# A change to a kernel

A Trainium2 kernel in raw Bass. Each change is traced through the code before it is run; then its result is given, and at the end why.

## The inputs

From the reference program:

~~~python
D_MODEL = 1024
BATCH = 1
SEQ = 256
DEPTH = 2
N_Q_HEADS = 8
N_KV_HEADS = 2
HEAD_DIM = 128
Q_GROUP = N_Q_HEADS // N_KV_HEADS
ATTN_WIDTH = N_Q_HEADS * HEAD_DIM
KV_WIDTH = N_KV_HEADS * HEAD_DIM
ROPE_AXIS_DIM = HEAD_DIM // 2
ROPE_THETA = 10000.0
GRID_W = 64
Q_BLOCK = 128
LRU_WIDTH = D_MODEL
LRU_BLOCKS = 8
LRU_BLOCK_W = LRU_WIDTH // LRU_BLOCKS
CONV_WIDTH = 4
CONV_PAD_LEFT = 2
CONV_PAD_RIGHT = 1
LRU_C = 8.0
N_BRANCHES = 2
IN_WIDTH = ATTN_WIDTH + 2 * KV_WIDTH + 2 * LRU_WIDTH + N_BRANCHES * D_MODEL
D_FF = 2816
N_EXPERTS = 8
TOP_K = 2
EXPERT_FF = 3584
N_DENSE = (DEPTH + 1) // 2
N_MOE = DEPTH // 2
N_MOD = 6
NORM_EPS = 1e-6
MEM_LEN = 256
MLA_HEADS = 6
MLA_NOPE = 64
MLA_ROPE = 32
MLA_V = 64
MLA_Q_RANK = 256
MLA_KV_RANK = 128
DIFF_HEADS = 6
DIFF_HD = 32
MOBA_HEADS = 4
MOBA_HD = 64
MOBA_BLOCK = 256
MOBA_TOPK = 3
MOBA_Q_CHUNK = 32
CROSS_HEADS = 4
CROSS_HD = D_MODEL // CROSS_HEADS
D_FF_2 = 4 * D_MODEL
EPS = 1e-6
NEG = -1e30
C_Q = MLA_Q_RANK
def setup_inputs(seed=0):
    out = dict(first_inputs(seed))
    for name, value in second_inputs(seed + 1).items():
        if name != "x":
            out[name + "_2"] = value
    return out
def setup_inputs(seed=0):
    import zlib
    import numpy as np
    out = dict(_drawn_inputs(seed))
    spreads = {}
    factors = {'q_norm_gain': 7.28,
     'k_norm_gain': 8.0,
     'lru_b_a': 8.0,
     'lru_b_x': 7.102,
     'router_b': 5.774,
     'attn_norm_2': 3.421,
     'mla_q_norm_2': 8.0,
     'mla_kv_norm_2': 8.0,
     'diff_lambda_q1_2': 3.888,
     'diff_lambda_k1_2': 8.0,
     'diff_sub_norm_2': 5.497,
     'cross_norm_2': 8.0,
     'mem_norm_2': 8.0,
     'final_norm_2': 2.878}
    for name, (base, spread) in spreads.items():
        noise = np.random.default_rng([zlib.crc32(name.encode()), seed]).standard_normal(out[name].shape)
        drawn = base * np.exp(spread * noise) if base else spread * noise
        out[name] = __import__('jax').numpy.asarray(drawn.astype(out[name].dtype))
    for name, factor in factors.items():
        out[name] = (out[name] * factor).astype(out[name].dtype)
    return out
~~~

## The kernel

This version passes the check below. Parts that the changes do not touch are left out, as marked.

~~~python
from contextlib import ExitStack
import math
import numpy as np
import concourse.bass as bass
from concourse import mybir
F32 = mybir.dt.float32
F32R = mybir.dt.float32r
I32 = mybir.dt.int32
ACT = mybir.ActivationFunctionType
ALU = mybir.AluOpType
X = mybir.AxisListType.X
P = 128
T = 256
TT = T // P
D = 1024
KD = D // P
# ... lines 17 to 24 left out
FF, EXPERTS, EFF = 2816, 8, 3584
# ... lines 26 to 29 left out
TURNS = EXPERTS + EXTRA
# ... lines 31 to 138 left out
    cut = events.index(("piece", 3 * 2 * GROUPS - 5, "up", GROUPS - 1, 1)) + 1
# ... lines 140 to 164 left out
class Tiles:
    def __init__(self):
        self.value, self.who, self.nth, self.bank, self.rotation = {}, {}, {}, {}, []
# ... lines 168 to 180 left out
        for l in range(L):
# ... lines 182 to 218 left out
            self.transposes("tr2", l)
            if l == 0:
                for kind, j in ffn_steps():
                    if (kind, j) == ("out", FT // 2 - 1):
                        for i in range(2 * TT - 1):
                            self.add(("ffn_out_part", i), "acc")
                    self.add(("ffn" if kind == "in" else "ffn_out", j), "dve" if kind == "in" else "acc")
# ... lines 226 to 231 stand in the diff
            self.add(("pa_first", l, 0), "acc")
            for t in range(TT):
                self.add(("pa", l, t), "act")
            self.add(("dqk_first", l, 0), "acc")
            for j in range(3):
# ... lines 237 to 253 left out
            self.add(memory_steps(l)[0], "acc")
# ... lines 255 to 335 left out
                self.add(memory_steps(l)[fill_at(s)[0]], "acc")
# ... lines 337 to 340 left out
    def add(self, key, who):
        self.value[key] = len(self.value) + 1
        self.who[key] = who
        if who != "acc":
            self.bank[key] = len(self.rotation)
            self.rotation.append(key)
            self.count[who] += 1
            self.nth[key] = self.count[who]
# ... lines 349 to 419 left out
        self.first_half, self.slot, self.ready, self.before = [], [], [], []
# ... lines 421 to 457 left out
    def add(self, key, last_read):
        self.items.append(key)
        self.last_read.append(last_read)
# ... lines 461 to 475 left out
def program(nc, I, out):
    plan, stream = Tiles(), Stream()
    with ExitStack() as ctx:
        sems = {}
        def sem(name):
            if name not in sems:
                sems[name] = ctx.enter_context(nc.semaphore(name))
            return sems[name]
# ... lines 484 to 491 left out
        ps = ctx.enter_context(nc.psum_tensor("ps", [P, 8, 512], F32))
# ... lines 493 to 498 left out
            def cut(self, *shape):
                n = int(np.prod(shape))
                v = arena[:, self.pos:self.pos + n]
                self.pos += n
                assert self.pos <= self.end, "the arena is full"
                if len(shape) == 1:
                    return v
                names = "abcd"[:len(shape)]
                return v.rearrange(f"p ({' '.join(names)}) -> p {' '.join(names)}",
                                   **dict(zip(names, shape)))
# ... lines 509 to 556 left out
        sg_at = one.pos
        one.cut(2 * KD * T + 3 * HALF_LINE)
        pp_at = one.pos
# ... lines 560 to 564 left out
        ones_row = Region(one.pos, P).cut(P)[0:1]
# ... lines 566 to 591 left out
        to_slots = Region(rope1_at, TT * P).cut(TT, P)
        to_tokens_at = expert.pos
        to_tokens = expert.cut(T)
        slot_index = expert.cut(P)
        y_at = expert.pos
        y_slots = expert.cut(D)
        y_hi_at = expert.pos
        weighted = Region(y_hi_at, TT * P).cut(TT, P)
        expert.cut(512)
        route_at = expert.pos
        silu_moe, hidden_moe = expert.cut(512), expert.cut(512)
        hi_at = expert.pos
# ... lines 604 to 614 left out
        before_me, all_ones = (Region(y_at + i * P, P).cut(P) for i in range(2))
        gain_row = Region(TT * D, D).cut(D)
        rpp = Region(y_at + 2 * TT * P, 512)
        rw = rpp.cut(KD, EXPERTS)
        rb = rpp.cut(EXPERTS)
        comb = Region(small_at, 22).cut(TT, TURNS)
        place = Region(small_at + 22, 24).cut(TT, TURNS + 1)
        rsm_at = Region(small_at + 46, 114)
        lg, eq, cum, w1, w2, top = (rsm_at.cut(TT, EXPERTS) for _ in range(6))
# ... lines 624 to 630 stand in the diff
        row_sum, row_index = rpp.cut(2 * TT), rsm_at.cut(2 * TT).bitcast(I32)
        of_turn = rpp.cut(2 * TT + 1, EXTRA, EXPERTS)
        of_turn_sum = rpp.cut(2 * TT + 1, EXTRA)
        two = Region(free_at, free_size)
        mask = two.cut(TT, T)
        dist = two.cut(TT, T)
        rope2 = two.cut(2, TT, ROPE // 2)
        inv_freq = two.cut(ROPE // 2)
        pipe_at = two.pos
# ... lines 640 to 644 left out
        cross_at = two.pos
# ... lines 646 to 718 left out
        value = plan.value
        ready = [sem(f"slot{h // 2}_{h % 2}_landed") for h in range(2 * RING_B)]
        pe_done = sem("pe_done")
        emptied = {"act": sem("act_emptied"), "dve": sem("dve_emptied")}
# ... lines 723 to 727 left out
        def bank(key):
            return ps[:, 4 + plan.bank[key] % 4, :]
        def acc(t, c):
            return ps[:, 2 * t + c, :]
        def wait_emptied(eng, key):
            eng.wait_ge(emptied[plan.who[key]], plan.nth[key])
        def full(eng, key):
            eng.wait_ge(pe_done, value[key])
# ... lines 736 to 833 left out
        def of_turn_at(first, per_turn, e, back=0):
# ... lines 835 to 891 left out
        def _(sp):
            for t in range(TT):
                sp.dma_start(x[:, t], I["x"][0, t * P:(t + 1) * P, :]).then_inc(sem(f"x_landed_{t}"), 16)
            def load(n):
                if stream.items[n][0] == "hold":
                    return
                if stream.before[n]:
                    sp.wait_ge(pe_done, max(value[stream.last_read[b]] for b in stream.before[n]))
                for dst, src in source(stream.items[n]):
                    sp.dma_start(dst, src).then_inc(ready[stream.first_half[n]], 16)
# ... lines 902 to 905 left out
            def load_turn(turn, expert, first):
                for i in range(per_turn):
                    n = stream.before_experts + i
                    s = stream.slot[n]
                    if not first:
                        before = stream.last_read[stream.before[n + per_turn][-1]]
                        sp.wait_ge(pe_done, (value[before] - turn_steps) + turn * turn_steps)
# ... lines 913 to 918 left out
                    elif stream.before[n]:
                        sp.wait_ge(pe_done, max(value[stream.last_read[b]] for b in stream.before[n]))
# ... lines 921 to 924 left out
                    dst, src = expert_source(what, expert, g, slot_mem(s))
                    sp.dma_start(dst, src).then_inc(ready[2 * s], 16)
# ... lines 927 to 942 left out
            sp.wait_ge(pe_done, value["moe_up", TURNS - 1, GROUPS - 1])
# ... lines 944 to 952 left out
        def _(pool):
            chain = [0]
            def link(ins):
                chain[0] += 1
                ins.then_inc(sem("pool_chain"), 1)
                pool.wait_ge(sem("pool_chain"), chain[0])
            def load(dst, src, name):
                pool.dma_start(dst, src).then_inc(sem(name), 16)
# ... lines 961 to 968 left out
            pool.wait_ge(pe_done, value["mr", 0, *FIRST_MODS[3]])
            for i, name in enumerate(("rope_cos", "rope_sin")):
                load(rope1[:, i], I[name].rearrange("(t p) f -> p t f", p=P), "rope1_landed")
            for l in range(L):
# ... lines 973 to 986 left out
                if l == 0:
                    pool.wait_ge(pe_done, value["yl", 0, 3])
# ... lines 989 to 997 left out
            pool.memset(all_ones, 1.0).then_inc(sem("route_constants"), 1)
# ... lines 999 to 1013 left out
            pool.wait_ge(pe_done, value["moe_down", TURNS - 1, GROUPS - 1])
            load(mem_nat, I["mem_2"][0].rearrange("(t p) d -> p t d", p=P), "mem_landed")
            pool.wait_ge(emptied["dve"], plan.nth["last_scatter", 2 * TT - 1])
# ... lines 1017 to 1038 left out
        def _(pe):
            freed_seen = {}
            def open_bank(key):
                n = plan.bank[key]
                if n >= 4:
                    before = plan.rotation[n - 4]
                    who, nth = plan.who[before], plan.nth[before]
                    if freed_seen.get(who, 0) < nth:
                        pe.wait_ge(emptied[who], nth)
                        freed_seen[who] = nth
                return bank(key)
            def done(mm):
                mm.then_inc(pe_done, 1)
# ... lines 1052 to 1061 left out
            def hT_ready(name, l):
                wait_emptied(pe, (name, l, 2))
                wait_emptied(pe, (name, l, 3))
# ... lines 1065 to 1067 left out
            def turn(name, l, src, sem_name, before):
# ... lines 1069 to 1108 left out
            def mix_weights(l, n):
                pe.wait_ge(sem("mix_rest_ready"), MIX_PIECES * l + n + 1)
                at, raw, rest, hi = mix_piece(l, n)
# ... lines 1112 to 1166 left out
            def weights_2(l, n):
                pe.wait_ge(sem("rest_ready_2"), N_2 * l + n + 1)
                at, raw, rest, hi = piece_2(l, n)
# ... lines 1170 to 1356 left out
            for l in range(L):
# ... lines 1358 to 1411 left out
                pe.wait_ge(sem("lru_split_ready"), l + 1)
                for c in range(2):
                    mix_T("yl", l, c, (lru_hi, lru_lo))
                modulation(l, 12)
                mix_out(l, (merged_hi, merged_lo))
                keep_busy(open_bank(("tr2", l, 0)), 8)
# ... lines 1418 to 1424 stand in the diff
                            mm = pe.matmul(acc(t, c), act[:, t * P:(t + 1) * P], w[:, m, c * 512:(c + 1) * 512],
                                           start=first, stop=last)
                    return mm
                if l == 0:
                    for n, (kind, j) in enumerate(steps_ffn):
# ... lines 1430 to 1462 left out
                                        for q in range(3):
                                            mm = out_part(t, c, m, q)
                                    if (t, c) != BY_TILE[-1]:
                                        done(mm)
                        done(mm)
# ... lines 1468 to 1485 stand in the diff
            def open_at(key_of, e):
                before = plan.rotation[plan.bank[key_of(1)] - 4]
                who = plan.who[before]
                pe.wait_ge(emptied[who], (plan.nth[before] - turn_empties[who]) + e * turn_empties[who])
                return bank(key_of(1))
            def scatter(b, t, c, y_part):
                hot = to_tokens_hot[:, t * P:(t + 1) * P]
                pe.matmul(b, hot, y_part, start=True, stop=False)
                done(pe.matmul(b, hot, y_lo[:, c], start=False, stop=True))
            def first_gather():
                for half in range(2):
                    b = open_bank(("first_gather", half))
                    for i in range(4):
                        k = 4 * half + i
                        for t in range(TT):
                            mm = pe.matmul(b[:, i * P:(i + 1) * P], xn_moe[:, t, k * P:(k + 1) * P],
                                           to_slots[:, t], start=(t == 0), stop=(t == 1))
                    done(mm)
            def expert_part(events, e, back=0):
# ... lines 1505 to 1538 left out
                for kind, *at in events:
# ... lines 1540 to 1547 left out
                    elif kind == "turn":
                        g = at[0]
                        pe.wait_ge(emptied["dve"], nth_at(lambda i: ("moe_up", i, g), e, back))
# ... lines 1551 to 1568 left out
            def skipped(e):
                pe.wait_ge(pe_done, (value["moe_up", 0, GROUPS - 1] - turn_steps) + e * turn_steps)
                pe.sem_inc(pe_done, turn_steps)
            keep_busy(acc(0, 0), 2)
            pe.wait_ge(sem("to_slots_ready"), 1)
            first_gather()
            keep_busy(acc(1, 0), 7)
            for j in range(4):
                wait_emptied(pe, plan.rotation[plan.bank["first_gather", 0] + 1 - j])
# ... lines 1578 to 1580 left out
            pe.wait_ge(pe_done, value["moe_up", TURNS - 1, GROUPS - 1])
            pe.sem_inc(pe_done, 2)
# ... lines 1583 to 1593 left out
            for l in range(L):
# ... lines 1595 to 1644 left out
                for j in range(6):
                    b = open_bank(("tra", l, j))
                    src = qh if j < 3 else ka
# ... lines 1648 to 1746 left out
        def _(act):
            chain = [0]
            taken = [0]
            def link(ins):
                chain[0] += 1
                ins.then_inc(sem("act_chain"), 1)
                act.wait_ge(sem("act_chain"), chain[0])
            def empty(ins, key):
                taken[0] += 1
                assert plan.who[key] == "act" and plan.nth[key] == taken[0], key
                ins.then_inc(emptied["act"], 1)
# ... lines 1758 to 1794 left out
            def round_2(l, n):
                at, raw, rest, hi = piece_2(l, n)
                act.wait_ge(ready[stream.first_half[at]], stream.ready[at])
                act.wait_ge(pe_done, value[last_in_buffer_2(l, n)])
# ... lines 1799 to 1809 left out
            def copy_memory(l, step):
                key = memory_steps(l)[step]
                act.wait_ge(pe_done, value[key])
                if key[0] == "ck":
                    dst = ckT[:, 2 * key[2]:2 * key[2] + 2].rearrange("p i n -> p (i n)")
                else:
                    dst = cv[:, key[3], 0:512]
                f(dst, ps[:, step % 4, :], ACT.Copy).then_inc(sem("memory_copied"), 1)
            def attention(units, b, l, scale, beside=None):
                n = len(units)
                probs = probs1 if b == 1 else probs2
                for s in range(n + 3):
                    if beside and 2 <= s < 2 + KD:
                        beside(s - 2)
                    if s < n:
                        for half in range(2 if units[s][0] == "diff" else 1):
# ... lines 1826 to 1828 left out
                            if before in plan.probs_of and plan.probs_of[before][0:2] == (b, l):
                                act.wait_ge(pe_done, value[("PT", *plan.probs_of[before])])
                            src = scores2[k % 2] if b == 2 else bank(("S", b, l, s, half))
# ... lines 1832 to 1853 left out
                    if b == 2 and 0 <= s - 2 < n and s < n:
                        u = s - 2
                        src = full(act, ("PT", b, l, u))
                        k = plan.unit[b, l, u]
                        if u >= 2:
                            act.wait_ge(pe_done, value[out_key(b, l, u - 2)])
                        empty(f(probsT2[k % 2], src, ACT.Copy), ("PT", b, l, u))
            def load(dst, src, name):
                act.dma_start(dst, src).then_inc(sem(name), 16)
# ... lines 1863 to 1866 left out
            for l in range(L):
                for name, at, n in (("conv_w", CW, 32), ("conv_b", CB, 8), ("lru_b_a", BA, 16),
                                    ("lru_b_x", BX, 16), ("lru_lambda", LAM, 16)):
                    v = I[name][l]
                    src = (v.rearrange("(k p) -> k p", p=P) if len(v.shape) == 1
# ... lines 1872 to 1887 left out
            def copy_rows(key):
                nth = all_mods.index(key)
                b = full(act, ("mr", *key))
                if nth:
                    act.wait_ge(pe_done, value[("mf", *all_mods[nth - 1])])
# ... lines 1893 to 1901 left out
            for l in range(L):
                if l:
                    deviation_of_sum(xn, BY_TILE)
                def round_piece(n):
                    at, raw, rest, hi = mix_piece(l, n)
                    act.wait_ge(ready[stream.first_half[at]], stream.ready[at])
                    if n >= HI_MIX:
                        act.wait_ge(pe_done, value[mix_done_key(l, n - HI_MIX)])
# ... lines 1910 to 1945 left out
                act.wait_ge(emptied["act"], taken[0])
# ... lines 1947 to 1962 left out
                act.wait_ge(emptied["act"], taken[0])
# ... lines 1964 to 1968 left out
                def lru_gates(d):
# ... lines 1970 to 1977 left out
                    act.wait_ge(emptied["act"], taken[0])
# ... lines 1979 to 2014 left out
                act.wait_ge(pe_done, value["O", 1, l, HEADS - 1])
# ... lines 2016 to 2065 left out
                def round_weights(n):
                    items, halves = ffn_piece(n)
                    act.wait_ge(pe_done, ffn_value(n - 2) if n >= 2 else value["wo", 0, TT - 1] if n else value["yl", 0, 3])
# ... lines 2069 to 2073 left out
                def round_hidden(j):
                    act.wait_ge(emptied["dve"], plan.nth["ffn", j])
                    if j >= 4:
                        act.wait_ge(pe_done, value["ffn_out", (j - 4) // 2])
# ... lines 2078 to 2084 left out
                else:
                    for j in (0, 2):
# ... lines 2087 to 2092 left out
                        for n in (j, j + 1):
                            wait_emptied(act, ("tr2", l, n))
# ... lines 2095 to 2097 left out
                    for n, (kind, j) in enumerate(steps_ffn):
                        if n + 2 < len(steps_ffn):
                            round_weights(n + 2)
                        if kind == "in":
                            b = full(act, ("ffn", j))
                            if j >= 4:
                                act.wait_ge(emptied["dve"], plan.nth["ffn", j - 4])
# ... lines 2105 to 2110 left out
            f(gap[:, 4:8], gap[:, 0:4], ACT.Sigmoid).then_inc(sem("top_weights"), 1)
            scale, shift = modc[:, 1, 3 * KD:4 * KD], modc[:, 1, 2 * KD:3 * KD]
            def round_y(c, dst):
                act.wait_ge(sem("y_gated"), 2 * (TURNS - 1) + c + 1)
                f(dst, y_slots[:, c * 512:(c + 1) * 512], ACT.Copy).then_inc(sem("y_rounded"), 1)
            def evict_tokens(b, gathered):
                act.wait_ge(pe_done, gathered)
# ... lines 2118 to 2120 left out
                ins.then_inc(emptied["act"], 1)
# ... lines 2122 to 2124 left out
            def round_weights_of(p, e):
# ... lines 2126 to 2129 left out
                act.wait_ge(pe_done, piece_done(p - HI_BUFFERS, e))
                f(weights_hi[:, p % HI_BUFFERS], piece_cols(slot_mem(s), p), ACT.Copy)\
                    .then_inc(sem("moe_rounded"), 1)
            def round_last_hidden(e, half):
                if half == 0:
                    act.wait_ge(pe_done, step_at(lambda i: ("moe_T", i, GROUPS - 1), e, 1))
                else:
                    act.wait_ge(pe_done, step_at(lambda i: ("moe_down", i, GROUPS - 2), e, 1))
# ... lines 2138 to 2140 left out
            def expert_head(e):
                for kind, *at in moe_head:
                    if kind == "piece":
                        p, what, g, half = at
                        if (what, half) == ("gate", 1):
                            act.wait_ge(pe_done, step_at(lambda i: ("moe_gate", i, g), e))
                            if g:
                                act.wait_ge(emptied["dve"], nth_at(lambda i: ("moe_up", i, g - 1), e))
                            f(silu_moe, bank(("moe_gate", 0, g)), ACT.Silu).then_inc(emptied["act"], 1)
                        if p + HI_BUFFERS < n_pieces:
                            round_weights_of(p + HI_BUFFERS, e)
                    elif kind == "turn":
                        act.wait_ge(pe_done, step_at(lambda i: ("moe_T", i, at[0]), e))
                        f(hidden_split_moe[:, 0, :], acc(1, 1), ACT.Copy).then_inc(sem("hidden_moe_rounded"), 1)
                    else:
                        act.wait_ge(pe_done, step_at(lambda i: ("back", i), e))
                        f(to_tokens, acc(1, 0)[:, 0:T], ACT.Copy, accum_out=slot_weight)\
                            .then_inc(sem("to_tokens_ready"), 1)
            def expert_turn(e):
                round_weights_of(0, e)
                evict_tokens(bank(("gather", 1, 0)), step_at(lambda i: ("gather", i, 0), e))
                act.wait_ge(emptied["act"], nth_at(lambda i: ("gather", i, 0), e))
                round_tokens(0)
                round_weights_of(1, e)
                act.wait_ge(emptied["dve"], nth_at(lambda i: ("gather", i, 1), e))
# ... lines 2166 to 2172 left out
            def skipped(e):
                n = turn_empties["act"]
                act.wait_ge(emptied["act"], (plan.nth["moe_gate", 0, GROUPS - 1] - n) + e * n)
                act.sem_inc(emptied["act"], n)
# ... lines 2177 to 2184 left out
            act.wait_ge(emptied["act"], plan.nth["first_gather", 0])
            round_tokens(0)
            act.wait_ge(emptied["dve"], plan.nth["first_gather", 1])
# ... lines 2188 to 2210 left out
            for l in range(L):
# ... lines 2212 to 2222 left out
                act.wait_ge(emptied["act"], taken[0])
# ... lines 2224 to 2308 left out
                def round_weights(n):
# ... lines 2310 to 2312 left out
                    act.wait_ge(pe_done, piece_step(l, n - 2) if n >= 2 else value["S", 3, l, CROSS_H - 1, 0])
# ... lines 2314 to 2316 left out
                def round_hidden(j):
                    act.wait_ge(sem("squared"), n2 * l + j + 1)
                    if j >= 4:
                        act.wait_ge(pe_done, value["mlp_down", l, j - 4])
# ... lines 2321 to 2341 left out
        def _(dve):
            chain = [0]
            taken = [0]
            def link(ins):
                chain[0] += 1
                ins.then_inc(sem("dve_chain"), 1)
                dve.wait_ge(sem("dve_chain"), chain[0])
            def empty(ins, key):
                taken[0] += 1
                assert plan.who[key] == "dve" and plan.nth[key] == taken[0], (key, taken[0])
                ins.then_inc(emptied["dve"], 1)
            def tt(o, a, b, op):
                return dve.tensor_tensor(o, a, b, op)
            def ts(o, a, s1, op0, s2=None, op1=None):
                return dve.tensor_scalar(o, a, s1, s2, op0) if op1 is None else dve.tensor_scalar(o, a, s1, s2, op0, op1)
            def stt(o, a, s, b, op0, op1):
                return dve.scalar_tensor_tensor(out=o, in0=a, scalar=s, in1=b, op0=op0, op1=op1)
# ... lines 2359 to 2363 left out
            def norm_tile(t, src, dst, name):
                inverse_deviation(t)
                for a, z in ((0, D),) if t == 0 else ((0, 512), (512, D)):
                    ts(dst[:, t, a:z], src[:, t, a:z], rstd[:, t:t + 1], ALU.mult).then_inc(sem(name), 1)
# ... lines 2368 to 2381 left out
            def add_branch(order, step, gate, tmp, before_last, after):
                base = parts_added[0]
                parts_added[0] += len(order)
                for i, (t, c) in enumerate(order):
                    if i == len(order) - 1:
                        before_last()
                    dve.wait_ge(pe_done, step(t, c))
# ... lines 2389 to 2398 left out
            def add_and_norm(order, step, gate, tmp, dst, name):
                first, last = (lambda: norm_tile(0, x, dst, name)), (lambda: norm_tile(1, x, dst, name))
# ... lines 2401 to 2404 left out
            def attention(units, b, l):
                n = len(units)
                probs = probs1 if b == 1 else probs2
                for s in range(n + 3):
                    if s < n:
                        kind, h = units[s]
                        for half in range(2 if kind == "diff" else 1):
# ... lines 2412 to 2414 left out
                            if b == 2:
# ... lines 2416 to 2424 left out
                                dve.wait_ge(emptied["dve"], taken[0])
# ... lines 2426 to 2428 left out
                    if 0 <= s - 1 < n:
                        kind, h = units[s - 1]
                        halves = 2 if kind == "diff" else 1
                        for half in range(halves):
# ... lines 2433 to 2436 left out
                            else:
                                dve.wait_ge(emptied["act"], plan.nth[key])
# ... lines 2439 to 2453 left out
                    if 0 <= s - 2 < n and (b != 2 or s >= n):
                        u = s - 2
                        src = full(dve, ("PT", b, l, u))
                        if u >= 2:
                            dve.wait_ge(pe_done, value[out_key(b, l, u - 2)])
                        dst = (probsT1 if b == 1 else probsT2)[plan.unit[b, l, u] % 2]
# ... lines 2460 to 2483 left out
                    if b == 2 and s == DIFF_H + 3:
                        dve.wait_ge(emptied["dve"], taken[0])
# ... lines 2486 to 2498 left out
            def rest_2(l, n):
                at, raw, rest, hi = piece_2(l, n)
                dve.wait_ge(sem("rounded_2"), N_2 * l + n + 1)
                tt(rest, raw, hi.bitcast(F32), ALU.subtract).then_inc(sem("rest_ready_2"), 1)
# ... lines 2503 to 2513 left out
            def rest_of_heads(l, name, nth, a, z):
                dve.wait_ge(sem(name + "_rounded"), nth)
                tt(hT_lo[:, a:z], oT[:, a:z], oT_hi[:, a:z].bitcast(F32), ALU.subtract).then_inc(sem(name + "_split"), 1)
# ... lines 2517 to 2525 left out
            def copy_first_rows(i):
                dve.wait_ge(pe_done, value["mr", 0, *FIRST_MODS[i]])
# ... lines 2528 to 2530 left out
            dve.wait_ge(pe_done, value["vt",])
# ... lines 2532 to 2542 left out
            def mod_ready(name, l, at):
                src = bmT[:, l, 0:16] if at == 0 else bmT[:, l, 24:40]
                if (name, l) == ("mA", 0):
                    for i in range(4):
                        dve.wait_ge(pe_done, value["mc", 0, *FIRST_MODS[i]])
# ... lines 2548 to 2555 left out
            for l in range(L):
# ... lines 2557 to 2560 left out
                def rest_of_piece(n):
                    at, raw, rest, hi = mix_piece(l, n)
                    dve.wait_ge(sem("mix_rounded"), MIX_PIECES * l + n + 1)
                    tt(rest, raw, hi.bitcast(F32), ALU.subtract).then_inc(sem("mix_rest_ready"), 1)
                def rest_of_h(j):
                    dve.wait_ge(sem("hT_mix_rounded"), 4 * l + j + 1)
                    tt(hT_lo[:, 2 * j:2 * j + 2], hT[:, 2 * j:2 * j + 2], hT_hi[:, 2 * j:2 * j + 2].bitcast(F32),
                       ALU.subtract).then_inc(sem("hT_split_mix_ready"), 1)
# ... lines 2569 to 2599 left out
                def lru(d):
                    dve.wait_ge(sem("decay_ready"), 2 * l + d + 1)
                    stt(rg, rg, 1.0, tg, ALU.add, ALU.mult).then_inc(sem("one_minus_a2"), 1)
# ... lines 2603 to 2664 left out
                            dve.wait_ge(sem("dve_chain"), chain[0] - KD + k + 1 if tap == 2 else chain[0] - KD + k + 1)
# ... lines 2666 to 2673 left out
                for j in range(5):
                    b = full(dve, ("trq", l, j))
                    dst = qT[:, 2 * j:2 * j + 2] if j < 4 else kT
# ... lines 2677 to 2706 left out
                for c in range(2):
                    rest_of_piece(29 + 2 * c)
                    for j in range(2 * c, 2 * c + 2):
# ... lines 2710 to 2712 left out
                        dve.wait_ge(emptied["dve"], taken[0])
                        m = hT[:, 2 * j:2 * j + 2].rearrange("p i n -> p (i n)")
                        tt(m, m, tmpT[:, j % 2], ALU.add).then_inc(sem("merged_part"), 1)
                    for j in range(2 * c, 2 * c + 2):
                        dve.wait_ge(sem("merged_rounded"), 4 * l + j + 1)
                        tt(merged_lo[:, 2 * j:2 * j + 2], hT[:, 2 * j:2 * j + 2],
                           merged_hi[:, 2 * j:2 * j + 2].bitcast(F32), ALU.subtract)\
# ... lines 2720 to 2724 left out
                def rest_of_weights(n):
                    items, halves = ffn_piece(n)
                    for half in range(2):
                        dve.wait_ge(sem("rounded_ready"), 2 * n + half + 1)
                        tt(ffn_piece_part(n, 1, half, False), halves[half],
                           ffn_piece_part(n, 0, half, True), ALU.subtract).then_inc(sem("rest_ready"), 1)
                def rest_of_hidden(j):
                    dve.wait_ge(sem("ffn_hidden_rounded"), j + 1)
                    tt(hidden_split_ffn[:, 1, j % 4], hg[:, j % 4], hidden_split_ffn[:, 0, j % 4].bitcast(F32),
                       ALU.subtract).then_inc(sem("ffn_hidden_split_ready"), 1)
# ... lines 2735 to 2739 left out
                if l:
                    modulated("tr2", l, scale, shift, hT)
                else:
                    for j in (1, 3):
                        b = full(dve, ("tr2", l, j))
# ... lines 2745 to 2748 left out
                        empty(ins, ("tr2", l, j))
                        for n in (j - 1, j):
                            dve.wait_ge(sem("ffn_hT_rounded"), n + 1)
                            tt(hT_lo[:, 2 * n:2 * n + 2], hT[:, 2 * n:2 * n + 2],
                               hT_hi_ffn[:, 2 * n:2 * n + 2].bitcast(F32), ALU.subtract)\
# ... lines 2754 to 2756 left out
                    for n, (kind, j) in enumerate(steps_ffn):
                        if n + 2 < len(steps_ffn):
                            rest_of_weights(n + 2)
                        if kind == "in":
# ... lines 2761 to 2763 left out
                                dve.wait_ge(sem("ffn_hidden_split_ready"), j - 3)
                            empty(tt(hg[:, j % 4], silu_b[:, j % 4], b[:, T:2 * T], ALU.mult), ("ffn", j))
                            if j >= 1:
                                rest_of_hidden(j - 1)
                            if j == FT - 1:
# ... lines 2769 to 2799 stand in the diff
            dve.memset(slot_weight, 0.0)
            dve.memset(to_tokens, 0.0).then_inc(sem("to_tokens_ready"), 1)
            dve.wait_ge(sem("route_constants"), 3)
# ... lines 2803 to 2812 stand in the diff
            def find_slots(e):
# ... lines 2814 to 2820 stand in the diff
                for t in range(TT):
                    link(ts(w2[:, t], w2[:, t], gap[:, 4 + t:5 + t], ALU.mult))
                    link(stt(comb[:, t, 0:EXPERTS], w1[:, t], gap[:, 6 + t:7 + t], w2[:, t], ALU.mult, ALU.add))
            def rest_of_routing():
                link(ts(crowded, n_tokens, float(P), ALU.is_gt))
                link(dve.tensor_tensor_scan(nth_crowded, ones8, crowded, 0.0, ALU.mult, ALU.add))
                for i in range(EXTRA):
                    ins = stt(picked[:, i], nth_crowded, float(i + 1), crowded, ALU.is_equal, ALU.mult)
                link(ins)
                one_row = lambda v: v.unsqueeze(1).to_broadcast([P, EXTRA, EXPERTS])
                for t in range(TT):
                    tt(of_turn[:, t], picked, one_row(cum[:, t]), ALU.mult)
                    tt(of_turn[:, TT + t], picked, one_row(comb[:, t, 0:EXPERTS]), ALU.mult)
                link(tt(of_turn[:, 2 * TT], picked, one_row(slot_index[:, 0:EXPERTS]), ALU.mult))
# ... lines 2835 to 2837 left out
                for t in range(TT):
                    dve.tensor_copy(comb[:, t, EXPERTS:TURNS], of_turn_sum[:, TT + t])
                    ins = ts(place[:, t, EXPERTS:TURNS], of_turn_sum[:, t], float(P + 1), ALU.subtract)
# ... lines 2841 to 2843 left out
                link(stt(crowded, slot_index[:, 0:EXPERTS], -float(P), crowded, ALU.mult, ALU.add))
                link(ts(here, place[:, :, 0:EXPERTS], float(P), ALU.is_ge))
                link(tt(here, here, crowded.unsqueeze(1).to_broadcast([P, TT, EXPERTS]), ALU.mult))
                link(tt(here, here, place[:, :, 0:EXPERTS], ALU.add))
                link(stt(here, slot_index[:, 0:EXPERTS].unsqueeze(1).to_broadcast([P, TT, EXPERTS]), float(P), here,
                         ALU.mult, ALU.add))
                link(tt(l2, chosen, w1, ALU.subtract))
                link(tt(after, here, l2, ALU.mult))
                link(tt(here, here, w1, ALU.mult))
# ... lines 2853 to 2856 left out
            def gated_y(before):
                dve.wait_ge(pe_done, before)
                for c in range(2):
                    stt(y_slots[:, c * 512:(c + 1) * 512], acc(0, c), slot_weight,
                        gb[:, 1, c * 512:(c + 1) * 512], ALU.mult, ALU.mult).then_inc(sem("y_gated"), 1)
            def rest_of_y(c, rounded_part):
# ... lines 2863 to 2880 stand in the diff
                dve.wait_ge(sem("moe_rounded"), (p + 1) + e * n_pieces)
                tt(piece_cols(rest_mem(s), p), piece_cols(slot_mem(s), p),
                   weights_hi[:, p % HI_BUFFERS].bitcast(F32), ALU.subtract).then_inc(sem("moe_rest_ready"), 1)
            def rest_of_hidden(nth, a, z, e, back=0):
                dve.wait_ge(sem("hidden_moe_rounded"), of_turn_at(nth, GROUPS + 1, e, back))
                tt(hidden_split_moe[:, 1, a:z], acc(1, 1)[:, a:z], hidden_split_moe[:, 0, a:z].bitcast(F32),
                   ALU.subtract).then_inc(sem("hidden_moe_ready"), 1)
# ... lines 2888 to 2890 left out
            def expert_head(e, after_third_turn=None):
                for kind, *at in moe_head:
                    if kind == "piece":
                        p, what, g, half = at
                        if (what, half) == ("up", 1):
                            dve.wait_ge(pe_done, step_at(lambda i: ("moe_up", i, g), e))
                            dve.wait_ge(emptied["act"], nth_at(lambda i: ("moe_gate", i, g), e))
                            tt(hidden_moe, silu_moe, bank(("moe_up", 0, g)), ALU.mult).then_inc(emptied["dve"], 1)
                            if g == TURN_AT - 2:
                                dve.wait_ge(sem("to_slots_ready"), 1 + e)
                                for t in range(TT):
                                    ins = ts(weighted[:, t], to_slots[:, t], comb[:, t, bass.ds(e, 1)], ALU.mult)
                                ins.then_inc(sem("weighted_ready"), 1)
                                dve.wait_ge(sem("weighted_ready"), 1 + e)
                                find_slots(e + 1)
# ... lines 2906 to 2913 left out
            def expert_turn(e):
                rest_of_weights_of(0, e)
                rest_of_tokens(bank(("gather", 1, 1)), step_at(lambda i: ("gather", i, 1), e), e)
# ... lines 2917 to 2926 left out
            def skipped(e):
                n = turn_empties["dve"]
                dve.wait_ge(emptied["dve"], (plan.nth["moe_up", 0, GROUPS - 1] - n) + e * n)
                dve.sem_inc(emptied["dve"], n)
                dve.sem_inc(sem("moe_rest_ready"), n_pieces)
                dve.sem_inc(sem("hidden_moe_ready"), GROUPS + 1)
                dve.sem_inc(acc_emptied, 1)
                dve.sem_inc(sem("to_tokens_hot_ready"), 1)
                dve.sem_inc(sem("y_gated"), 2)
# ... lines 2936 to 2942 stand in the diff
            rest_of_weights_of(4, 0)
            expert_head(0, rest_of_routing)
            over_turns(dve, expert_turn, skipped)
            def add_stored():
                dve.wait_ge(sem("y_back"), 16 * 2 * TT)
                for t in range(TT):
# ... lines 2949 to 2953 left out
            taken[0] += TURNS * turn_empties["dve"] - 1
# ... lines 2955 to 2960 left out
            for t in range(TT):
# ... lines 2962 to 2965 left out
                dve.wait_ge(emptied["dve"], taken[0])
# ... lines 2967 to 2979 left out
            def second_block_tables():
# ... lines 2981 to 2983 left out
                for t in range(TT):
                    link(ts(dist[:, t], posk, posq[:, t:t + 1], ALU.subtract))
                    ins = stt(dist[:, t], dist[:, t], -1.0, dist[:, t], ALU.mult, ALU.max)
# ... lines 2987 to 2996 left out
                link(ts(ang[:, 1], ang[:, 1], magic, ALU.subtract))
                for c in (c1, c2, c3):
                    link(stt(ang[:, 0], ang[:, 1], -c, ang[:, 0], ALU.mult, ALU.add))
# ... lines 3000 to 3019 left out
            for l in range(L):
# ... lines 3021 to 3063 left out
                dve.wait_ge(emptied["dve"], taken[0])
# ... lines 3065 to 3097 left out
                dve.sem_inc(emptied["dve"], 2)
# ... lines 3099 to 3112 left out
                def rest_of_weights(n):
                    item, halves, number = piece(l, n)
                    for half in range(2):
                        dve.wait_ge(sem("rounded_ready"), 2 * number + half + 1)
                        tt(piece_part(number, 1, half, False), halves[half],
                           piece_part(number, 0, half, True), ALU.subtract).then_inc(sem("rest_ready"), 1)
                def rest_of_hidden(j):
                    dve.wait_ge(sem("hidden_rounded"), n2 * l + j + 1)
                    tt(hidden_split[:, 1, j % 4], squared[:, j % 2], hidden_split[:, 0, j % 4].bitcast(F32),
                       ALU.subtract).then_inc(sem("hidden_split_ready"), 1)
# ... lines 3123 to 3173 left out
~~~

## The check

Each version is built for the chip and then run in the instruction-level simulator with its race detector on. The run must end, and the outputs must be finite and agree with the reference within bounds. A version can fail by a data race, a semaphore race, a deadlock, NaN or inf, wrong values, a read of memory that it has not written, or a refusal by the build. The simulator fills memory that was never written with NaN and refuses most reads of bytes that still belong to an earlier tile.

## Change 1, to the kernel above

~~~diff
--- before.py
+++ after.py
@@ -226,6 +226,7 @@
             else:
                 self.add(("rt",), "dve")
                 self.add(("pos",), "dve")
+                self.add(("counts",), "acc")
                 self.experts()
         for l in range(L):
             self.transposes("tr3", l)
@@ -624,7 +625,8 @@
         gap = rsm_at.cut(EXPERTS)
         more = rsm_at.cut(EXTRA).bitcast(I32)
         expert_of = rsm_at.cut(EXTRA).bitcast(I32)
-        l2, top2, chosen = (rpp.cut(TT, EXPERTS) for _ in range(3))
+        l2, cum2, chosen = (rpp.cut(TT, EXPERTS) for _ in range(3))
+        nth_second = rpp.cut(TT)
         ones8, n_tokens, crowded, nth_crowded = (rpp.cut(EXPERTS) for _ in range(4))
         picked = rpp.cut(EXTRA, EXPERTS)
         row_of = rpp.cut(2, TT, EXPERTS)
@@ -1418,7 +1420,8 @@
                 turn("tr2", l, xn if l == 0 else xn_moe, "xn_ready", 3 * (2 * l + 1))
                 pe.wait_ge(acc_emptied, acc_uses[0])
                 keep_busy(acc(0, 0), 3 if l else 12)
-                hT_ready("tr2", l)
+                if l == 0:
+                    hT_ready("tr2", l)
                 def down(w, act, m, first, last):
                     for t in range(TT):
                         for c in range(2):
@@ -1468,18 +1471,19 @@
                     acc_uses[0] += 1
             pe.wait_ge(sem("router_landed"), 32)
             b = open_bank(("rt",))
-            for t in range(TT):
-                for k in range(KD):
+            for k in range(KD):
+                if k % 2 == 0:
+                    wait_emptied(pe, ("tr2", 1, k // 2))
+                for t in range(TT):
                     mm = pe.matmul(b[:, t * EXPERTS:(t + 1) * EXPERTS], hT[:, k, t * P:(t + 1) * P], rw[:, k, :],
-                                   start=(k == 0), stop=(k == KD - 1))
+                                   start=(k == t == 0), stop=(k == KD - 1 and t == TT - 1))
             done(mm)
             keep_busy(acc(0, 0), 9)
             pe.wait_ge(sem("route_constants"), 3)
             pe.wait_ge(sem("chosen_ready"), 1)
             b = open_bank(("pos",))
-            pe.matmul(b[:, 0:EXPERTS], before_me, chosen[:, 0], start=True, stop=True)
-            pe.matmul(b[:, EXPERTS:2 * EXPERTS], before_me, chosen[:, 1], start=True, stop=False)
-            pe.matmul(b[:, EXPERTS:2 * EXPERTS], all_ones, chosen[:, 0], start=False, stop=True)
+            pe.matmul(b[:, 0:2 * EXPERTS], before_me, chosen.rearrange("p t e -> p (t e)"), start=True, stop=False)
+            done(pe.matmul(b[:, EXPERTS:2 * EXPERTS], all_ones, chosen[:, 0], start=False, stop=True))
             pe.matmul(b[:, 2 * EXPERTS:3 * EXPERTS], all_ones, chosen[:, 0], start=True, stop=False)
             done(pe.matmul(b[:, 2 * EXPERTS:3 * EXPERTS], all_ones, chosen[:, 1], start=False, stop=True))
             base_acc = acc_uses[0]
@@ -2769,31 +2773,31 @@
                                 rest_of_hidden(j)
                     add_and_norm(BY_TILE, lambda t, c: value["ffn_out", FT // 2 - 1] if (t, c) == BY_TILE[-1]
                                  else value["ffn_out_part", 2 * t + c], gb[:, 1], tmp1, xn, "xn_ready")
+            link(dve.memset(ones8, 1.0))
             b = full(dve, ("rt",))
             dve.wait_ge(sem("router_landed"), 32)
+            empty(tt(lg, b[:, 0:TT * EXPERTS].rearrange("p (t e) -> p t e", t=TT),
+                     rb.unsqueeze(1).to_broadcast([P, TT, EXPERTS]), ALU.add), ("rt",))
+            dve.wait_ge(emptied["dve"], taken[0])
             for t in range(TT):
-                ins = tt(lg[:, t], b[:, t * EXPERTS:(t + 1) * EXPERTS], rb, ALU.add)
-            empty(ins, ("rt",))
-            dve.wait_ge(emptied["dve"], taken[0])
-            def first_of_largest(src, top8, dst):
-                for t in range(TT):
-                    ins = dve.max(top8[:, t], src[:, t])
-                link(ins)
-                for t in range(TT):
-                    ins = ts(eq[:, t], src[:, t], top8[:, t, 0:1], ALU.is_equal)
-                link(ins)
-                for t in range(TT):
-                    ins = dve.tensor_tensor_scan(cum[:, t], ones8, eq[:, t], 0.0, ALU.mult, ALU.add)
-                link(ins)
-                link(ts(cum, cum, 1.0, ALU.is_equal))
-                link(tt(dst, eq, cum, ALU.mult))
-            link(dve.memset(ones8, 1.0))
-            first_of_largest(lg, top, w1)
-            link(stt(l2, w1, -3e38, lg, ALU.mult, ALU.add))
-            first_of_largest(l2, top2, w2)
+                ins = dve.max(top[:, t], lg[:, t])
+            link(ins)
+            for t in range(TT):
+                ts(eq[:, t], lg[:, t], top[:, t, 0:1], ALU.is_equal)
+                ts(l2[:, t], lg[:, t], top[:, t, 1:2], ALU.is_equal)
+                ins = ts(nth_second[:, t:t + 1], top[:, t, 1:2], top[:, t, 0:1], ALU.is_equal, 1.0, ALU.add)
+            link(ins)
+            for t in range(TT):
+                dve.tensor_tensor_scan(cum[:, t], ones8, eq[:, t], 0.0, ALU.mult, ALU.add)
+                ins = dve.tensor_tensor_scan(cum2[:, t], ones8, l2[:, t], 0.0, ALU.mult, ALU.add)
+            link(ins)
+            stt(w1, cum, 1.0, eq, ALU.is_equal, ALU.mult)
+            for t in range(TT):
+                ins = stt(w2[:, t], cum2[:, t], nth_second[:, t:t + 1], l2[:, t], ALU.is_equal, ALU.mult)
+            link(ins)
             tt(chosen, w1, w2, ALU.add).then_inc(sem("chosen_ready"), 1)
             for t in range(TT):
-                ins = tt(gap[:, t:t + 1], top2[:, t, 0:1], top[:, t, 0:1], ALU.subtract)
+                ins = tt(gap[:, t:t + 1], top[:, t, 1:2], top[:, t, 0:1], ALU.subtract)
             link(ins)
             ts(gap[:, 2:4], gap[:, 0:2], -1.0, ALU.mult).then_inc(sem("top_gap"), 1)
             dve.memset(place, -1.0)
@@ -2803,10 +2807,14 @@
             link(dve.tensor_copy(slot_index, slot_index.bitcast(I32)))
             b = full(dve, ("pos",))
             pos = b[:, 0:2 * EXPERTS].rearrange("p (t e) -> p t e", t=TT)
-            dve.tensor_copy(n_tokens, b[:, 2 * EXPERTS:3 * EXPERTS])
-            empty(stt(cum, pos, 1.0, chosen, ALU.add, ALU.mult), ("pos",))
+            link(stt(cum, pos, 1.0, chosen, ALU.add, ALU.mult))
+            for t in range(TT):
+                ins = ts(to_slots[:, t], slot_index, cum[:, t, 0:1], ALU.subtract, -1.0, ALU.is_equal)
+            ins.then_inc(sem("to_slots_ready"), 1)
+            link(ts(place[:, :, 0:EXPERTS], cum, 1.0, ALU.subtract))
+            dve.wait_ge(pe_done, value["counts",])
+            empty(dve.tensor_copy(n_tokens, b[:, 2 * EXPERTS:3 * EXPERTS]), ("pos",))
             dve.wait_ge(emptied["dve"], taken[0])
-            link(ts(place[:, :, 0:EXPERTS], cum, 1.0, ALU.subtract))
             def tokens_hot(e):
                 dve.wait_ge(sem("to_tokens_ready"), 1 + e)
                 ts(to_tokens_hot[:, :], to_tokens, 0.0, ALU.is_gt).then_inc(sem("to_tokens_hot_ready"), 1)
@@ -2814,7 +2822,6 @@
                 for t in range(TT):
                     ins = ts(to_slots[:, t], slot_index, place[:, t, bass.ds(e, 1)], ALU.is_equal)
                 ins.then_inc(sem("to_slots_ready"), 1)
-            find_slots(0)
             tokens_hot(0)
             def weigh_tokens():
                 dve.wait_ge(sem("top_weights"), 1)
@@ -2863,18 +2870,21 @@
                 dve.wait_ge(sem("y_rounded"), c + 1)
                 tt(y_lo[:, c], y_slots[:, c * 512:(c + 1) * 512], rounded_part.bitcast(F32), ALU.subtract)\
                     .then_inc(sem("y_split_ready"), 1)
-            def rest_of_tokens(b, gathered, e):
+            def rest_of_tokens(b, gathered, e, first=False):
                 def rest(half):
                     dve.wait_ge(sem("xg_rounded"), (half + 1) + e * 2)
                     tt(xg_lo[:, 4 * half:4 * half + 4, :], xg[:, 4 * half:4 * half + 4],
                        xg_hi[:, 4 * half:4 * half + 4, :].bitcast(F32), ALU.subtract).then_inc(sem("xg_split_ready"), 1)
+                if first:
+                    rest(0)
                 dve.wait_ge(pe_done, gathered)
                 for i in range(4):
                     k = 4 + i
                     ins = ts(xg[:, k], b[:, i * P:(i + 1) * P], scale[:, k:k + 1], ALU.mult,
                              shift[:, k:k + 1], ALU.add)
                 ins.then_inc(emptied["dve"], 1)
-                rest(0)
+                if not first:
+                    rest(0)
                 rest(1)
             def rest_of_weights_of(p, e):
                 s = stream.slot[piece_slot(p)]
@@ -2936,7 +2946,7 @@
             taken[0] += 1
             rest_of_weights_of(0, 0)
             weigh_tokens()
-            rest_of_tokens(bank(("first_gather", 1)), value["first_gather", 1], 0)
+            rest_of_tokens(bank(("first_gather", 1)), value["first_gather", 1], 0, first=True)
             for p in range(1, 4):
                 rest_of_weights_of(p, 0)
             dve.sem_inc(acc_emptied, 1)
~~~

### Trace

1. The hunks, in order.
- Plan: new key `("counts",)`, kind "acc". It adds one `pe_done` value and takes no bank.
- Buffers: `top2` becomes `cum2`; `nth_second = rpp.cut(TT)` is added, and later `rpp` cuts move by 2 words.
- PE: `hT_ready("tr2", l)` runs only for l = 0.
- PE router: loop order becomes k outer, t inner, with waits per k pair and a single `start`.
- PE "pos" bank: two prefix matmuls merge into one, and a new `done` comes before the two count matmuls.
- DVE routing: `lg` in one instruction, top two taken from one `max`.
- DVE "pos": `cum` is read after the first `done`; `to_slots` is written from `cum`; `n_tokens` is read after `value["counts",]`.
- `find_slots(0)` is removed.
- `rest_of_tokens(first=True)` moves `rest(0)` earlier.

2. Counting `pe_done`. `add` gives `value[key] = len(self.value) + 1`. With `value["rt",] = v`, "pos" is v+1 and "counts" is v+2. PE calls `done` once for "rt", once after the `all_ones, chosen[:, 0]` matmul into columns 8:16, and once after the last count matmul. That is three increments for three keys. "counts" is "acc", so `rotation`, `bank` and `nth` do not shift. The counts agree.

3. Space in `rpp` (512 words). `rw` 64, `rb` 8, `l2/cum2/chosen` 48, `nth_second` 2, four vectors 32, then `picked`, `row_of` 32, `row_sum` 4, and the `of_turn` pair. `TURNS` is 11 from `Region(small_at, 22).cut(TT, TURNS)`, so EXTRA = 3. Then `picked` is 24, `of_turn` 120 and `of_turn_sum` 15. The visible total is 349 words. Lines 628 to 630 may cut more but are not all printed; 2 extra words leave a wide margin on the visible sum.

4. Removed `hT_ready` for l = 1. It waited for transposes 2 and 3 to be emptied. Does the router now read `hT` too early? At k = 0, 2, 4, 6 PE waits for `("tr2", 1, 0..3)`. The pattern `hT[:, 2 * n:2 * n + 2]` ties transpose n to chunks 2n and 2n+1, so every chunk is waited for before it is read. The body of `modulated` is left out. `open_bank(("rt",))` still waits for its bank's previous user. This closes on the `wait_emptied` line.

5. Router accumulation. Only k = 0, t = 0 has `start`. The Trainium skill, "PSUM — Partial Sum Buffer", states that a first matmul clears the written-bits of the whole bank on the quadrants it writes, and that a later matmul without the flag overwrites where the bit is clear.
- k = 0, t = 0: clears the bits and writes columns 0:8 on 128 partitions.
- k = 0, t = 1: columns 8:16 have clear bits, so they are overwritten.
- k = 1..7: both column groups add.
The columns are disjoint, which is the condition that page sets for this idiom. The logits are right.

6. "pos" values. The first matmul has `start=True` and N = 16. `chosen` is a contiguous cut of shape [2, 8], so `"p t e -> p (t e)"` is legal. The second matmul adds tile 0's totals onto columns 8:16, where the bits are set. The third, with `start=True` on columns 16:24, clears bits but not data, so columns 0:16 survive. The values equal the old ones.

7. "pos" ordering. `bank(key)` is `ps[:, 4 + plan.bank[key] % 4, :]`, one 2 KiB bank. All four matmuls write it on partitions 0 to 127.
- PE increments `pe_done` to v+1 at the second matmul.
- PE then issues the third and fourth matmuls into columns 16:24 with no wait in front of them.
- DVE runs `full(dve, ("pos",))`, which waits for `pe_done >= v+1`, then `stt(cum, pos, 1.0, chosen, ...)`, which reads columns 0:16 of the same bank.

Does anything order that read against the two count matmuls? DVE waits for v+2 only after the `cum`, `to_slots` and `place` instructions. PE waits on DVE next at `to_slots_ready`, which comes after the count matmuls. The earlier wait on `route_constants` concerns Pool. No semaphore lies between the read and those two writes in either direction.

The bytes are disjoint. The Trainium skill, "PSUM — Partial Sum Buffer", states that a TensorE write and a VectorE read in one bank and quadrant collide even on disjoint columns, and that the guard must be by bank, not by address. Before the change `value["pos",]` came from the last matmul of the bank, which ordered the read after all writes. Now it does not. This is an unordered pair of engines on one PSUM bank.

8. Top-two logic. `dve.max` gives 8 values and the old code took element 0 as the largest. That element 1 is the second largest rests on descending order, which the Trainium skill does not say.
- No tie: `nth_second` = 0 + 1 = 1, and `w2` marks the first match of the second value.
- Tie: `nth_second` = 2, `l2` equals `eq`, and `w2` marks the second match. This agrees with the old masking.

Same-engine reads: `ones8` is linked, `lg` is guarded by the `emptied["dve"]` wait, and each group ends in `link` on its last instruction. `w1` is written just before the linked `w2` instructions, in the same grouped form. `gap` reads `top`, linked four groups earlier. `l2` is rewritten in `rest_of_routing` before its later use. `cum2` and `nth_second` are written before they are read. The `tt` for `lg` has one PSUM input, and `rb` is broadcast along a free dimension.

9. `to_slots`. The new form tests `slot_index - cum == -1`, that is slot = cum − 1, the value `place` receives. A token not chosen has cum = 0, so slot = −1 and nothing matches. `cum` is linked first, and `slot_index` is linked at its copy. `to_slots_ready` still gets one increment in place of `find_slots(0)`, so the waits `1 + e` hold. `first_gather` opens other banks, and reuse of the "pos" bank waits on the `empty` now attached to the `n_tokens` copy.

10. `rest(0)` first. It waits for `xg_rounded >= 1`. ACT does `round_tokens(0)` after its own `emptied["act"]` wait for `first_gather` 0 and before it waits on DVE for `first_gather` 1. No cycle shows in the printed lines; lines 2177 to 2184 are left out. The `xg_split_ready` order stays 0 then 1.

11. Weighing. Counts, values and waits close in steps 2 to 6 and 8 to 10. Step 7 stays open: the DVE read of columns 0:16 and the PE writes to columns 16:24 share a bank with no ordering on any schedule. A detector that tracked only bytes would let it through, since the columns are disjoint. One that guards banks reports it at the `stt` into `cum`. The forecast is a PSUM bank conflict.

Verdict before the run: it fails with a data race (chance of passing: 27 in 100).

### Result

The version failed with a data race.

~~~text
PsumBankConflict: PSUM bank conflict (core 0): DVE READ(ps) and the earlier PE WRITE(ps) both use PSUM bank 6, partitions 0-31, and nothing orders them: the earlier instruction is PE instruction #4781 and engine DVE is only synchronized with PE instructions through #4779.
Prior Instruction I-6366 :  PE Matmult out=[dt.float32@ps_set+3088:[[4096, 128], [1, 8]]] in=[dt.float32@arena_set+18480:[[32720, 128], [1, 8]], dt.float32@arena_set+17984:[[32720, 128], [1, 128]]] start_tensor_calc=False stop_tensor_calc=True tile_size=(128, 128) tile_position=(0, 0)  update:S[pe_done]++1
Current Instruction I-18333 : DVE TensorScalarPtr wait:S[pe_done]>=294 out=[dt.float32@arena_set+13262:[[32720, 128], [1, 16]]] in=[dt.float32@ps_set+3072:[[4096, 128], [1, 16]], 1, dt.float32@arena_set+18472:[[32720, 128], [1, 16]]] op0=AluOpType.add reverse0=False op1=AluOpType.mult reverse1=False apply_transpose=False is_tensor_scalar_addr=False is_scalar_tensor_tensor=True is_tensor_tensor_scan=False negate_second_output=False  update:S[dve_chain]++1
~~~

## Trying a fix

Step 7 found this fault. The message's prior Matmult, PE #4781, is the fourth matmul: column 16 of bank 6 (3088 against 3072), from `chosen[:, 1]`. The `stt` into `cum` waits for `pe_done` 294, the new `done`, and knows PE only through #4779. The counts need another bank.

~~~diff
--- before.py
+++ after.py
@@ -1485,6 +1485,6 @@
             pe.matmul(b[:, 0:2 * EXPERTS], before_me, chosen.rearrange("p t e -> p (t e)"), start=True, stop=False)
             done(pe.matmul(b[:, EXPERTS:2 * EXPERTS], all_ones, chosen[:, 0], start=False, stop=True))
-            pe.matmul(b[:, 2 * EXPERTS:3 * EXPERTS], all_ones, chosen[:, 0], start=True, stop=False)
-            done(pe.matmul(b[:, 2 * EXPERTS:3 * EXPERTS], all_ones, chosen[:, 1], start=False, stop=True))
+            pe.matmul(acc(1, 1)[:, 0:EXPERTS], all_ones, chosen[:, 0], start=True, stop=False)
+            done(pe.matmul(acc(1, 1)[:, 0:EXPERTS], all_ones, chosen[:, 1], start=False, stop=True))
             base_acc = acc_uses[0]
             def open_at(key_of, e):
@@ -2814,5 +2814,5 @@
             link(ts(place[:, :, 0:EXPERTS], cum, 1.0, ALU.subtract))
             dve.wait_ge(pe_done, value["counts",])
-            empty(dve.tensor_copy(n_tokens, b[:, 2 * EXPERTS:3 * EXPERTS]), ("pos",))
+            empty(dve.tensor_copy(n_tokens, acc(1, 1)[:, 0:EXPERTS]), ("pos",))
             dve.wait_ge(emptied["dve"], taken[0])
             def tokens_hot(e):
~~~

The counts go to bank 3, so bank 6 takes no write after the `done` that the `stt` awaits. The layer's `acc_emptied` wait precedes them; the printed `keep_busy` calls use banks 0 and 2; the `wait_emptied` loop before the experts likely covers "pos", whose `empty` is the copy. No count or space changes. The chief risk is a second fault in the earlier `rest(0)`, since the memory of `xg_lo` is not printed. Chance of passing: 82 in 100.

The patched version passed the check.

The run confirms the cure in the simulator, the counts in bank 3 included; it was not run on a chip. The early read of columns 0:16 into `cum` stays, and `empty` still holds bank 6 until the `n_tokens` copy. Two phrases are too wide: "takes no write" (later keys reuse bank 6, behind `emptied`), and "printed `keep_busy` calls use banks 0 and 2", since `keep_busy(open_bank(("tr2", l, 0)), 8)` uses a rotating bank. The reach of the `wait_emptied` loop rests on the body of `self.experts()`, which is left out: with j = 2 the loop waits for the key just before `("first_gather", 0)` in the rotation, which is "pos" only if `experts` adds no bank key before it. "The counts need another bank" is too strict: making the `stt` wait for `value["counts",]` would order the pair as well, but would give up the early read.

## Why change 1 failed

The rule comes from the Trainium skill, "PSUM — Partial Sum Buffer": two engines must be ordered per bank and quadrant, even on disjoint columns. In the original kernel the same count matmuls were safe, because the one `done` for "pos" sat on the last of them.

On a chip (not run), that page says an overlap raises `PSUM_COLLISION` and colliding reads mostly return wrong data, here the slot positions in `cum`.

The trace in hindsight. Step 7 decided it. One remark of step 3 is false: lines 628 to 630 are all printed in the diff (the cuts of the four vectors, `picked` and `row_of`), and its sum of 349 words already counts them. The result settles the doubt of step 11: the checker reports a shared bank even where the bytes are disjoint. Steps 4 and 10 rested in part on left-out lines (`modulated`, the ACT code before `round_tokens(0)`), and step 8 on a descending order of `dve.max` that no printed line shows; the patched version keeps that code unchanged and passed, so for the run made in the simulator those doubts close. The same run answers the doubt about `xg_lo` and the earlier `rest(0)`.

To carry over. When a `done` is added or moved earlier in a run of matmuls so that a reader can start sooner, list every matmul issued after it and check that none writes the PSUM bank and quadrant being read unless a wait orders the two, whichever comes first; disjoint columns do not protect the read.
